# A change to a kernel

A Trainium2 kernel in raw Bass. Each change is traced through the code before it is run; then its result is given, and at the end why.

## The inputs

From the reference program:

~~~python
D_MODEL = 1024
BATCH = 1
SEQ = 512
DEPTH = 2
DEC_BATCH = 8
DEC_SEQ = 8
PAST_LEN = 4096
PAGE_SIZE = 128
EXPAND = 2
D_MIX = EXPAND * D_MODEL
D_SSD = D_MIX // 2
D_RET = D_MIX // 4
D_POOL = D_MIX // 4
SSD_HEAD_DIM = 64
SSD_HEADS = D_SSD // SSD_HEAD_DIM
SSD_GROUPS = 2
SSD_HPG = SSD_HEADS // SSD_GROUPS
SSD_STATE = 128
CONV_WIDTH = 4
CONV_DIM = D_SSD + 2 * SSD_GROUPS * SSD_STATE
SSD_CHUNK = 128
RET_HEADS = 8
RET_HEAD_DIM = D_RET // RET_HEADS
RET_CHUNK = 128
ROPE_BASE = 10000.0
POOL_WINDOWS = (2, 4, 8, 16)
POOL_GROUPS = len(POOL_WINDOWS)
POOL_GROUP_DIM = D_POOL // POOL_GROUPS
POOL_BUF = max(POOL_WINDOWS) - 1
EPS = 1e-6
IN_SIZES = (D_SSD, CONV_DIM, SSD_HEADS, D_RET, D_RET, D_RET, D_RET, D_POOL, D_POOL)
D_IN_PROJ = sum(IN_SIZES)
kernel_name = "hymba_style_ssd_retention_pool_decoder_step"
_drawn_inputs = setup_inputs
def setup_inputs(seed: int = 0) -> dict:
    key = jax.random.key(seed)
    ks = jax.random.split(key, 20)
    f32 = jnp.float32
    nrm = lambda k, s: jax.random.normal(k, s, f32)
    x_prompt = nrm(ks[0], (BATCH, SEQ, D_MODEL))
    x_sample = nrm(ks[1], (DEC_BATCH, DEC_SEQ, D_MODEL))
    state_ssm = 0.1 * nrm(ks[2], (DEPTH, DEC_BATCH, SSD_HEADS, SSD_HEAD_DIM, SSD_STATE))
    state_conv = nrm(ks[3], (DEPTH, DEC_BATCH, CONV_WIDTH - 1, CONV_DIM))
    state_ret = 0.1 * nrm(ks[4], (DEPTH, DEC_BATCH, RET_HEADS, RET_HEAD_DIM, RET_HEAD_DIM))
    state_pool = nrm(ks[5], (DEPTH, DEC_BATCH, POOL_BUF, D_POOL))
    norm_w = 1.0 + 0.02 * nrm(ks[6], (DEPTH, D_MODEL))
    w_in = nrm(ks[7], (DEPTH, D_MODEL, D_IN_PROJ)) * D_MODEL ** -0.5
    conv_w = nrm(ks[8], (DEPTH, CONV_WIDTH, CONV_DIM)) * CONV_WIDTH ** -0.5
    conv_b = 0.02 * nrm(ks[9], (DEPTH, CONV_DIM))
    dt0 = jnp.exp(jax.random.uniform(ks[10], (DEPTH, SSD_HEADS), f32, math.log(1e-3), math.log(1e-1)))
    dt_bias = dt0 + jnp.log(-jnp.expm1(-dt0))
    a_log = jnp.log(jax.random.uniform(ks[11], (DEPTH, SSD_HEADS), f32, 1.0, 16.0))
    d_skip = 1.0 + 0.1 * nrm(ks[12], (DEPTH, SSD_HEADS))
    ssd_norm_w = 1.0 + 0.02 * nrm(ks[13], (DEPTH, D_SSD))
    ret_norm_w = 1.0 + 0.02 * nrm(ks[14], (DEPTH, D_RET))
    pool_w = nrm(ks[15], (DEPTH, POOL_GROUPS, POOL_GROUP_DIM, POOL_GROUP_DIM)) * POOL_GROUP_DIM ** -0.5
    pool_scale = 1.0 + 0.1 * nrm(ks[16], (DEPTH, D_POOL))
    w_out = nrm(ks[17], (DEPTH, D_MIX, D_MODEL)) * D_MIX ** -0.5
    final_norm_w = 1.0 + 0.02 * nrm(ks[18], (D_MODEL,))
    return {"x_prompt": x_prompt, "x_sample": x_sample,
            "state_ssm": state_ssm, "state_conv": state_conv, "state_ret": state_ret, "state_pool": state_pool,
            "norm_w": norm_w, "w_in": w_in, "conv_w": conv_w, "conv_b": conv_b,
            "dt_bias": dt_bias, "a_log": a_log, "d_skip": d_skip,
            "ssd_norm_w": ssd_norm_w, "ret_norm_w": ret_norm_w,
            "pool_w": pool_w, "pool_scale": pool_scale, "w_out": w_out, "final_norm_w": final_norm_w}
def setup_inputs(seed=0):
    import zlib
    import numpy as np
    out = dict(_drawn_inputs(seed))
    spreads = {}
    factors = {'ssd_norm_w': 3.532, 'ret_norm_w': 22.563, 'final_norm_w': 8.461, 'pool_scale': 5.128}
    for name, (base, spread) in spreads.items():
        noise = np.random.default_rng([zlib.crc32(name.encode()), seed]).standard_normal(out[name].shape)
        drawn = base * np.exp(spread * noise) if base else spread * noise
        out[name] = __import__('jax').numpy.asarray(drawn.astype(out[name].dtype))
    for name, factor in factors.items():
        out[name] = (out[name] * factor).astype(out[name].dtype)
    return out
~~~

## The kernel

This version passes the check below. Parts that the changes do not touch are left out, as marked.

~~~python
# ... lines 1 to 4 stand in the diff
F32 = mybir.dt.float32
F32R = mybir.dt.float32r
ALU = mybir.AluOpType
ACT = mybir.ActivationFunctionType
P = 128
DEPTH = 2
D_MODEL = 1024
SEQ = 512
NB, NT = 8, 8
# ... lines 14 to 16 left out
KT = D_MODEL // P
HEADS = 16
HD = 64
PAIRS = HEADS // 2
GROUPS = 2
CH = 128
TILES = SEQ // CH + 1
# ... lines 24 to 26 left out
CONV_CHUNKS = 12
# ... lines 28 to 36 left out
U_GRET = U_POOL + 4
U_GPOOL = U_GRET + RP
U_Z = U_GPOOL + 4
# ... lines 40 to 47 left out
CONV_ORDER = (8, 9, 10, 11, 0, 1, 2, 3, 4, 5, 6, 7)
# ... lines 49 to 57 left out
S_RST = S_RET + 2 * TILES
S_SSD = S_RST + NB // 2
S_SST = S_SSD + 2 * TILES
S_GATE = S_SST + NB // 2
# ... lines 62 to 65 left out
POOL_SLOTS = (U_POOL, U_POOL + 1, S_SSD + 2, S_SSD + 4)
assert S_SST == U_GPOOL + 4 and S_RL + 1 < U_OUT and S_SST >= U_Z and S_GATE + PAIRS // 2 <= U_OUT
# ... lines 68 to 77 left out
    at, n = {}, 0
# ... lines 79 to 82 left out
        at[name] = (n, w)
# ... lines 84 to 88 left out
        self.eng, self.chain, self.of, self.n, self.last = eng, chain, of, 0, None
    def go(self, ins, signal=None, n=None, layer=None):
        if signal is None:
            self.n += 1
            signal, n = self.chain, self.n
        else:
            signal, n = self.of(signal, n, layer)
        ins.then_inc(signal, 1)
        self.last = (signal, n)
    def settle(self):
        if self.last is not None:
            self.eng.wait_ge(*self.last)
            self.last = None
# ... lines 102 to 105 left out
def trunk(nc: bass.Bass, a):
    with ExitStack() as ctx:
        top = [(nc.sbuf_base + 63) // 64 * 64]
        def place(name, shape, dt=F32, at=None):
            size = 4
            for d in shape[1:]:
                size *= d
            off = top[0] if at is None else at
            t = nc.alloc_sbuf_tensor_at(name, shape, dt, offset=off)
            if at is None:
                top[0] = off + (size + 31) // 32 * 32
                assert top[0] <= nc.sbuf_usable_end, (name, top[0] - nc.sbuf_usable_end)
            return t
        each = {}
        def sem(name, per_layer=0):
            s = ctx.enter_context(nc.semaphore(name))
            each[s.num] = per_layer
            return s
        def counted(now):
            def of(signal, n, layer=None):
                return signal, n + each[signal.num] * (now() if layer is None else layer)
# ... lines 127 to 130 left out
        w_lo = place("w_lo", [P, 2, KT, P], F32R)
        work = top[0]
        mix = place("mix", [P, 2, 2, 4, TOK], F32R)
# ... lines 134 to 139 stand in the diff
              for i, o in enumerate((2048, 3072, 4096, 5120, 0, 1024, 6144, 8192))]
        rw = work + 4 * 4608
        rs0 = place("ret0", [P, 2, STRIPS, RP, HD], at=work + 4 * 2048)
# ... lines 143 to 155 left out
        cvt_at = top[0]
        cvt = place("conv_out", [P, 2, PHALO])
        tmp = place("tmp", [P, 2, TOK])
# ... lines 159 to 164 stand in the diff
        hvec = place("head_vec", [HEADS, 2])
        pw = place("pool_w", [P, 4, P])
        cst = place("conv_state", [P, CONV_CHUNKS, NB, 3])
# ... lines 168 to 173 left out
        wdt_all = place("w_dt", [P, KT * DT_W + HEADS], at=tokv_at)
        wdt = wdt_all[:, 0:KT * DT_W].rearrange("p (k n) -> p k n", k=KT)
        fold = wdt_all[:, KT * DT_W:]
# ... lines 177 to 182 stand in the diff
        dt_raw, dt_e, dt_u, dt_l, dt_r, dt_s, dt_v, dt_w, reset = (xbc[0:HEADS, i, :] for i in range(9))
        cum = stk[0:HEADS, 0:TOK]
        ret_sq = (tmp[:, 0, :], tmp[:, 1, :], xbc[:, 8, :], xbc[:, 9, :])
        rstds = (rstd[:, :], ssq[:, :])
        sq_hi = [place(f"branch_square_high_{g}", [P, TOK], F32R, at=xbc_at + 4 * (TOK + SMP) * (8 + g))[:, :]
                 for g in range(GROUPS)]
        sq_lo = [place(f"branch_square_low_{g}", [P, TOK], F32R, at=(halo_at, cvt_at)[g])[:, :] for g in range(GROUPS)]
# ... lines 190 to 195 left out
        cpad = place("c_padded", [P, GROUPS, NB, 32], at=vtok_at)
        pad_eps = place("pad_eps", [P, 3])
        pad, eps = pad_eps[:, 0:2], pad_eps[:, 2:3]
        kwm = [place("k_to_end_seq_0", [P, RP * P], at=masked)[0:SMP, :],
# ... lines 200 to 204 left out
        mb = ctx.enter_context(nc.psum_tensor("misc", [P, 4, 512], F32))
# ... lines 206 to 213 left out
        def cols(t):
            return slice(t * CH, t * CH + (CH if t < TILES - 1 else SMP))
        def rows(t):
            return CH if t < TILES - 1 else SMP
        def cols_twice(t):
            return slice(t * CH, (t + 1) * CH)
        def strip(i):
            return slice(32 * i, 32 * (i + 1))
# ... lines 222 to 264 left out
        halo_used = sem("halo_used", 16)
        xbc_ok = sem("xbc_ready", CONV_CHUNKS)
        rot = sem("rotated", 2 * RP)
# ... lines 268 to 273 stand in the diff
        s_M = sem("ssd_weights", TILES)
        s_S = sem("ssd_state_sum", TILES - 1)
        s_Y = sem("ssd_y_sum", TILES)
        s_y = sem("ssd_y_read", TILES)
        s_h = sem("ssd_state", TILES - 1)
# ... lines 279 to 304 left out
        rp_out = sem("ret_state_stored", 32)
# ... lines 306 to 311 left out
        b_hi = sem("branch_squares_high", GROUPS)
        b_lo = sem("branch_squares_split", GROUPS)
        b_add = sem("branch_squares_added", PAIRS)
        b_sum = sem("branch_norm_sum", RP + GROUPS)
        b_rstd = sem("branch_rstd", RP + GROUPS)
        b_ln = sem("branch_norm_sum_read", RP + GROUPS)
# ... lines 318 to 339 left out
        chain_v, chain_a, chain_p = sem("vector_order"), sem("scalar_order"), sem("pool_order")
# ... lines 341 to 346 left out
        def _(sp):
# ... lines 348 to 351 left out
            def spread(t):
                done = cum_in[t % 2]
                if t >= 2:
                    sp.wait_ge(*of(s_Y, t - 1))
                if t < TILES - 1:
                    src = a["cum"][0:HEADS * SEQ].rearrange("(t n) -> t n", t=4)[t:t + 1, :]
                    sp.dma_start(decay[:, t % 2, :, :].rearrange("p h n -> p (h n)"),
                                 src.to_broadcast([P, HEADS * CH])).then_inc(done, 16)
                else:
                    src = a["cum"][HEADS * SEQ:].rearrange("(o h n) -> o h n", o=1, h=HEADS)
                    sp.dma_start(decay[:, t % 2, :, 0:SMP], src.to_broadcast([P, HEADS, SMP])).then_inc(done, 16)
# ... lines 363 to 365 left out
            def beside(l, s):
# ... lines 367 to 388 left out
                if s == S_RST - 1:
                    sp.wait_ge(*of(r_s, TILES - 1))
                    for e in range(2):
                        r = slice(e * HD, (e + 1) * HD)
                        sp.dma_start(a["ret_p"][l, r], rS[r, :, e * HD:(e + 1) * HD]).then_inc(rp_out, 16)
# ... lines 394 to 402 left out
                if S_SSD <= s < S_SST and (s - S_SSD) % 2 == 1:
# ... lines 404 to 406 left out
                    if t == TILES - 2:
                        sp.wait_ge(*of(s_h, TILES - 1))
                        sp.dma_start(a["ssm_p"][l], hT[:, :]).then_inc(hp_out, 16)
                        sp.wait_ge(*of(s_Y, TILES - 1))
                        load_four(l, 0)
                    if t == TILES - 1:
                        sp.wait_ge(*of(s_Y, TILES))
# ... lines 414 to 475 left out
        def _(pe):
# ... lines 477 to 510 left out
            def project_first():
                pe.wait_ge(*of(dt_w_ok, 1))
                dt_parts(0, 2)
                for step in range(KT + LAG):
# ... lines 515 to 519 left out
                    for u, k in ((1, step - LAG), (0, step)):
# ... lines 521 to 526 left out
                        elif k == (0 if u else KT // 2):
# ... lines 528 to 545 left out
            def project(u, between=None, at=KT - 1, then=None, then_at=KT):
                pe.wait_ge(*of(w_split, u + 1))
                o = u - U_OUT
                if u == 1:
                    pe.wait_ge(*of(x_new, 2 * OUT_CHUNKS, l - 1))
                elif o < 2:
                    pe.wait_ge(*of(evac, u - 1))
                else:
                    pe.wait_ge(*of(x_new, o - 1))
                for half in range(2):
                    for k in range(KT):
                        if half == 0 and u == EARLY:
                            pe.wait_ge(*of(h_lo, k + 1))
                        if half == 0 and o == 0:
                            pe.wait_ge(*of(mix_lo, k + 1))
                        if half == 0 and o == OUT_CHUNKS:
                            pe.wait_ge(*of(y_lo, k + 1))
                        mm = products(u, half, k)
                        if half * KT + k == at and between is not None:
                            between()
                        if half * KT + k == then_at and then is not None:
                            then()
                mm.then_inc(proj, 1)
# ... lines 569 to 584 left out
            def ssd_turn(t):
# ... lines 586 to 589 left out
                else:
                    pe.wait_ge(*of(s_h, t))
# ... lines 592 to 594 left out
                for g in range(GROUPS):
                    pe.matmul(mb[0:n, 2, g * P:g * P + n], xbc[:, 8 + g, cols(t)], xbc[:, 10 + g, cols(t)],
                              start=True, stop=True)
# ... lines 598 to 611 stand in the diff
                    pe.wait_ge(*of(s_ec, t))
                for j in range(PAIRS):
                    if t < TILES - 1:
# ... lines 615 to 617 left out
                    for e in range(2):
                        h = 2 * j + e
                        r = slice(e * HD, (e + 1) * HD)
                        mm = pe.matmul(dst[r, :], xdt[0:n, h * HD:(h + 1) * HD], decay[0:n, t % 2, h, 0:n],
                                       start=True, stop=not inter)
                        if inter:
                            mm = pe.matmul(dst[r, :], hT[:, h * HD:(h + 1) * HD], cdec_t[:, h, :],
                                           start=False, stop=True)
                mm.then_inc(s_Y, 1)
            def ssd_inter(q):
                if q == 0:
                    pe.wait_ge(*of(s_y, TILES))
                    pe.wait_ge(*of(s_bt, TILES))
# ... lines 631 to 633 left out
                for g in range(GROUPS):
# ... lines 635 to 643 left out
            def ssd_sums(q, g):
# ... lines 645 to 650 left out
                for i in range(STRIPS):
                    mm = pe.matmul(mb[:, i, :], bseq_[strip(i), q, g * P:(g + 1) * P],
                                   xdw[strip(i), g * 512:(g + 1) * 512], start=True, stop=True)
                mm.then_inc(hs_S, 1)
            def ret_turn(t):
# ... lines 656 to 663 left out
                for j in range(RP):
                    for e in range(2):
                        r = slice(e * HD, (e + 1) * HD)
# ... lines 667 to 673 left out
            def ret_y(t):
# ... lines 675 to 678 left out
                for j in range(RP):
                    dst = mb[:, 0, j * P:j * P + n]
                    halves_of = [(slice(e * HD, (e + 1) * HD), slice(j * P + e * HD, j * P + (e + 1) * HD))
# ... lines 682 to 690 left out
                if t < TILES - 1:
                    for j in range(RP):
                        for e in range(2):
                            r = slice(e * HD, (e + 1) * HD)
# ... lines 695 to 742 left out
            def pool_mm_(g):
                pe.wait_ge(*of(pooled_ok, g + 1))
                pe.wait_ge(*of(evac, U_GPOOL + g + 1))
                dst = acc_of(whole(l, U_GPOOL + g))
                for half in range(2):
                    mm = pe.matmul(dst[:, half, :], pw[:, g, :], halves(vT[:, g, :])[:, half, :],
                                   start=True, stop=True)
                mm.then_inc(pool_mm, 1)
# ... lines 751 to 777 left out
            for l in range(DEPTH):
# ... lines 779 to 782 left out
                for u in range(1, UNITS if l + 1 < DEPTH else UNITS - 2):
                    if U_GPOOL + 2 <= u < U_GPOOL + 6:
                        pe.wait_ge(*of(pool_out, u - U_GPOOL - 1))
                    if u == S_RST:
                        project(u, lambda: ret_inter(0), 2, lambda: ret_inter(1), KT + 1)
                    elif S_RST < u <= S_RST + 2:
                        project(u, lambda: ret_sums(u - S_RST - 1))
                    elif u == S_SST:
                        def beside():
                            pool_mm_(3)
                            ssd_inter(0)
                        project(u, beside)
                    elif u == S_SST + 1:
                        project(u, lambda: ssd_inter(1))
                        ssd_inter_turn()
                    elif u == S_SST + 2:
                        project(u, lambda: ssd_sums(0, 0))
                    elif u == S_SST + 3:
                        project(u, lambda: ssd_sums(0, 1), 2)
                        ssd_sums(1, 0)
                    elif u == S_SST + 4:
                        project(u, lambda: ssd_sums(1, 1), KT)
                    elif u == S_NORM + 3:
# ... lines 806 to 813 stand in the diff
                        dt_folded()
                    if U_GPOOL < u < U_GPOOL + 4 and (u - S_SSD) % 2 == 1:
                        pool_mm_(u - U_GPOOL - 1)
# ... lines 817 to 826 left out
                    if S_SSD <= u < S_SST:
                        t = (u - S_SSD) // 2
                        (ssd_turn if (u - S_SSD) % 2 == 0 else ssd_y)(t)
# ... lines 830 to 834 left out
        def _(eng):
# ... lines 836 to 839 left out
            def high(unit):
# ... lines 841 to 843 left out
                go(act(w_hi[:, unit % 2, :, :], w_raw[:, unit % RAW, :, :], ACT.Copy), w_hid, unit + 1, 0)
            def raw_high(j, at):
                go(act(raw_h(0, j), x[:, j, :], ACT.Copy, scale=vec[:, V_NW + j:V_NW + j + 1]), p_hi, j + 1, at)
            def split_y(j):
                eng.wait_ge(*of(y_full, j + 1))
                go(act(hin[:, 0, j, :], xbc[:, j, :], ACT.Copy), y_hi, j + 1)
            def half_high(u):
                for j in (2 * u, 2 * u + 1):
                    eng.wait_ge(*of(h_full, j + 1))
                    go(act(hin[:, 0, j, :], x[:, j, :], ACT.Copy), h_hi, j + 1)
# ... lines 854 to 862 left out
            def read_out(u):
                src = acc_of(whole(l, u))
                if u < U_CONV:
# ... lines 866 to 869 left out
                    go(act(halves(qk[:, i, :]), src, ACT.Copy, scale=1.0 if i < RP else HD ** -0.5), evac, u + 1)
                elif u < U_GRET:
# ... lines 872 to 875 left out
                    go(act(hb[:, w:w + HALF], src[:, 0, :], ACT.Copy))
                    go(act(hb[:, w + HALF:w + SEQ], src[:, 1, 0:SEQ - HALF], ACT.Copy))
                    go(act(hb[:, w + SEQ:].rearrange("p (b n) -> p b n", b=NB)[:, :, w:],
                           src[:, 1, SEQ - HALF:].rearrange("p (b n) -> p b n", b=NB), ACT.Copy), evac, u + 1)
                elif u < U_GPOOL:
                    go(act(halves(qk[:, RP + u - U_GRET, :]), src, ACT.Silu), evac, u + 1)
                elif u < U_Z:
                    i = u - U_GPOOL
# ... lines 884 to 893 left out
            def ssd_row_exps(t):
                m = decay[:, t % 2, :, :]
                eng.wait_ge(*of(cum_in[t % 2], 16 * (t // 2 + 1)))
                if t < TILES - 1:
                    if t == 1:
                        eng.wait_ge(*of(ret_free, 1))
                    else:
# ... lines 901 to 907 stand in the diff
                    go(act(els[:, :, :], ms[:, :, :, NT - 1], ACT.Exp), s_row, t)
                    eng.wait_ge(*of(ecs_in, 32))
                    go(act(ecs[:, :, :], ecs[:, :, :], ACT.Exp), ecs_ok, 1)
# ... lines 911 to 934 left out
            def ret_slot(t):
# ... lines 936 to 939 left out
                go(act(vtok[0:n, :], mb[0:n, 3, :], ACT.Copy), r_v, t + 1)
# ... lines 941 to 944 left out
            for j in range(KT):
                if j == 1:
                    eng.wait_ge(w0_in, 16)
                    go(act(w_hi[:, 0, 0:KT // 2, :], w_raw[:, 0, 0:KT // 2, :], ACT.Copy), w0_hi, 1)
                if j == 4:
                    eng.wait_ge(*of(s_raw[0], 16))
                    go(act(w_hi[:, 0, KT // 2:KT, :], w_raw[:, 0, KT // 2:KT, :], ACT.Copy), w_hid, 1, 0)
# ... lines 952 to 960 left out
            for l in range(DEPTH):
                for u in range(UNITS if l + 1 < DEPTH else UNITS - 2):
                    if u == S_SST + 1:
                        eng.wait_ge(*of(hs_I, 2))
                        go(act(itok[:, :], mb[:, 2:4, :].rearrange("p a n -> p (a n)"), ACT.Copy), hs_E, 1)
# ... lines 966 to 969 left out
                    if m >= 0:
# ... lines 971 to 978 left out
                        if l + 1 == DEPTH:
                            settle()
                            go(act(x[:, m, :], x[:, m, :], ACT.Copy, scale=T("fnw")[:, m:m + 1]))
# ... lines 982 to 987 left out
                    if u == 0:
                        eng.wait_ge(*of(dt_sum, 1))
                        go(act(halves(cvt[:, 0, 0:TOK]), mb[:, 0:2, 0:HALF], ACT.Copy), dt_part_ok, 1)
                    eng.wait_ge(*of(proj, u + 1))
                    even = S_SSD <= u < S_SST and (u - S_SSD) % 2 == 0
                    if even:
                        t = (u - S_SSD) // 2
                        if t > 0:
# ... lines 996 to 1003 stand in the diff
                        read_out(u)
                    if u < KT // 2:
                        half_high(u)
# ... lines 1007 to 1022 left out
                    if U_CONV < u <= U_POOL:
# ... lines 1024 to 1029 left out
                        go(act(xbc_two[:, k, SEQ:].rearrange("p (a b n) -> p a b n", a=2, b=NB),
                               sampled.unsqueeze(1).to_broadcast([P, 2, NB, NT]), ACT.Silu, bias=cb),
                           xbc_ok, i + 1)
                    if S_RET <= u < S_RST and (u - S_RET) % 2 == 0:
                        ret_slot((u - S_RET) // 2)
                    if S_RET <= u < S_RET + 4:
# ... lines 1036 to 1041 stand in the diff
                        ssd_clamp(t, 0, 2)
                    if u == S_RN:
                        eng.wait_ge(*of(rs_y, 1))
# ... lines 1045 to 1051 left out
                    if u == S_RL:
                        for i in range(RP):
                            eng.wait_ge(*of(ret_full, i + 1))
                            go(act(mix[:, 1, 0, i, :], qk[:, i, :], ACT.Copy), mix_hi, i + 1)
                    if S_NORM <= u < S_NORM + GROUPS:
# ... lines 1057 to 1065 left out
                        go(act(sq_hi[g], z_gate[g], ACT.Copy), b_hi, g + 1)
                    if u == S_NORM + GROUPS + 1:
                        eng.preload_act_table_set("natural_log_exp_and_others")
                        two_rstd(RP, PAIRS // GROUPS * P)
                    for j in Y_AT.get(u - S_NORM - GROUPS - 2, ()):
                        split_y(j)
            def square_half(m, half):
# ... lines 1073 to 1076 left out
                go(act(halves(x[:, m, :])[:, half, :], halves(x[:, m, :])[:, half, :], ACT.Copy,
# ... lines 1078 to 1093 left out
        def _(eng):
# ... lines 1095 to 1098 left out
            def split(unit):
                eng.wait_ge(*of(w_hid, unit + 1, 0))
                go(V.tensor_tensor(w_lo[:, unit % 2, :, :], w_raw[:, unit % RAW, :, :],
                                   w_hi[:, unit % 2, :, :].bitcast(F32), ALU.subtract), w_split, unit + 1, 0)
            def raw_low(j, at):
                eng.wait_ge(*of(p_hi, j + 1, at))
                go(V.scalar_tensor_tensor(out=raw_h(1, j), in0=x[:, j, :], scalar=v_(V_NW + j),
                                          in1=raw_h(0, j).bitcast(F32), op0=ALU.mult, op1=ALU.subtract), p_lo, j + 1, at)
            def add_square(j, at):
                eng.wait_ge(*of(sqd, j + 1, at))
                settle()
                if j == KT - 1:
                    go(V.tensor_tensor(ssq[:, :], ssq[:, :], tmp[:, j % 2, :], ALU.add), sq_all, at, 0)
                elif j == 0:
                    go(V.tensor_copy(ssq[:, :], tmp[:, j % 2, :]), sq_add, j + 1, at)
                else:
                    go(V.tensor_tensor(ssq[:, :], ssq[:, :], tmp[:, j % 2, :], ALU.add), sq_add, j + 1, at)
            def read_early(u):
# ... lines 1117 to 1121 left out
                go(V.tensor_tensor(halves(dst), src, halves(rstd[:, :]), ALU.mult), evac, u + 1)
# ... lines 1123 to 1147 left out
            def dt_part(k):
                if k == 0:
# ... lines 1150 to 1152 left out
                    go(V.scalar_tensor_tensor(out=dt_r, in0=dt_u, scalar=1.0, in1=dt_e, op0=ALU.subtract,
                                              op1=ALU.subtract))
                elif k == 2:
                    eng.wait_ge(*of(dt_s3, 1))
                    settle()
                    go(V.tensor_tensor(dt_r, dt_l, dt_r, ALU.subtract))
                    settle()
                    go(V.scalar_tensor_tensor(out=dt_r, in0=dt_raw, scalar=0.0, in1=dt_r, op0=ALU.max, op1=ALU.add))
                elif k == 3:
                    go(V.tensor_scalar(dt_v, dt_r, na[:, 0:1], -1.0, ALU.mult, ALU.mult))
                    go(V.tensor_copy(stk[32:32 + HEADS, 0:TOK], dt_r))
                    settle()
                    go(V.tensor_tensor_scan(cum, reset, dt_v, 0.0, ALU.mult, ALU.add))
                elif k == 4:
                    for q, (o, n, w) in enumerate(((0, TILES - 1, CH), (SEQ, NB, NT))):
                        cu = cum[:, o:o + n * w].rearrange("p (a b) -> p a b", a=n)
                        lastc = cu[:, :, w - 1:w].to_broadcast([HEADS, n, w])
                        i = V.tensor_tensor(dt_s[:, o:o + n * w].rearrange("p (a b) -> p a b", a=n), lastc, cu,
                                            ALU.subtract)
# ... lines 1172 to 1175 left out
                elif k == 6:
                    eng.wait_ge(*of(wl_ok, 1))
                    go(V.tensor_tensor(stk[64:64 + HEADS, 0:TOK], dt_w, dt_r, ALU.mult))
                    settle()
                    go(V.tensor_copy(gm[0:96, 0, :].rearrange("p (a n) -> p a n", a=2), stk[:, SEQ:].unsqueeze(1).to_broadcast([96, 2, SMP])), stk_ok, 1)
            def conv(i):
# ... lines 1182 to 1189 left out
                go(V.tensor_scalar(o, h[:, 3:3 + CVO], w[3], None, ALU.mult))
                for c in (2, 1, 0):
                    settle()
                    ins = V.scalar_tensor_tensor(out=o, in0=h[:, c:c + CVO], scalar=w[c], in1=o, op0=ALU.mult,
                                                 op1=ALU.add)
# ... lines 1195 to 1198 left out
            def rotate(i):
# ... lines 1200 to 1204 left out
                go(V.tensor_tensor(cvt[:, 1, 0:TOK], cvt[:, 0, 0:TOK], T("sin"), ALU.mult))
                go(V.tensor_tensor(q, q, T("cos"), ALU.mult))
                settle()
                go(V.tensor_tensor(q, q, cvt[:, 1, 0:TOK], ALU.add), rot, i + 1)
            def heads(ap, n=HEADS):
                return ap.rearrange("p (h d) -> p h d", h=n)
            def before(u):
                if U_GPOOL < u < U_GPOOL + 5:
                    pool_gate(u - U_GPOOL - 1)
# ... lines 1214 to 1218 left out
                if u == S_SST + 2:
                    ssd_decayed(4, 6)
                    ssd_add(0, 0)
                if u == S_SST + 3:
                    ssd_add(0, 1)
                if u == S_SST + 4:
                    ssd_add(1, 0)
                    ssd_add(1, 1)
            def ssd_1(t):
# ... lines 1228 to 1230 left out
                dt_b = tokv[:, t, 32:48].unsqueeze(2).to_broadcast([P, HEADS, HD])
                dw_b = tokv[:, t, 64:80].unsqueeze(2).to_broadcast([P, HEADS, HD])
                settle()
                go(V.tensor_tensor(heads(xdt[:, :]), src, dt_b, ALU.mult))
                go(V.tensor_tensor(heads(xdw[:, :]), src, dw_b, ALU.mult))
# ... lines 1236 to 1243 stand in the diff
                    m = decay[0:n, t % 2, 8 * g:8 * g + 8, 0:n]
                    ins = V.tensor_tensor(m, m, gm[0:n, g, 0:n].unsqueeze(1).to_broadcast([n, 8, n]), ALU.mult)
                    if g == 0:
# ... lines 1247 to 1249 left out
            def c_decay(t):
                eng.wait_ge(*of(s_row, t))
                settle()
                for g in range(GROUPS):
                    ins = V.tensor_tensor(cdec_t[:, 8 * g:8 * g + 8, :], cdec_t[:, 8 * g:8 * g + 8, :],
                                          xbc[:, 10 + g, cols(t)].unsqueeze(1).to_broadcast([P, 8, CH]), ALU.mult)
                    if g == 0:
# ... lines 1257 to 1280 stand in the diff
                    else:
                        src = mb[:, 2, j * SMP:(j + 1) * SMP]
                    y = xbc[:, j, cols(t)]
                    ins = V.scalar_tensor_tensor(out=y, in0=y, scalar=v_(V_DS + j), in1=src, op0=ALU.mult,
                                                 op1=ALU.add)
# ... lines 1286 to 1289 left out
            def ssd_b_seq():
                eng.wait_ge(*of(s_bt, TILES))
                settle()
                for q in range(2):
                    go(V.tensor_scalar(bseq_[:, q, :], btok[:, :, :].rearrange("p g n -> p (g n)"),
                                       T("bmask")[:, q:q + 1], None, ALU.mult), b_seq, q + 1)
            def ssd_decayed(first, end):
# ... lines 1297 to 1299 left out
                for n in range(first, end):
                    b = SEQ_OF[n]
                    go(V.tensor_tensor(heads(h0[n][:, :]), heads(h0[n][:, :]),
                                       els[:, :, b:b + 1].to_broadcast([P, HEADS, HD]), ALU.mult))
            def ssd_add(q, g):
                eng.wait_ge(*of(hs_S, 2 * q + g + 1))
                settle()
                c = slice(g * 512, (g + 1) * 512)
                for i in range(STRIPS):
                    h = h0[STRIPS * q + i]
                    ins = V.tensor_tensor(h[:, c], h[:, c], mb[:, i, :], ALU.add)
# ... lines 1311 to 1314 left out
            def ssd_sample_y():
# ... lines 1316 to 1318 left out
                for i in range(2):
                    at = slice(i * HD, (i + 1) * HD)
# ... lines 1321 to 1323 left out
                    go(V.tensor_tensor(e_i, e_i, turned, ALU.mult))
                settle()
                go(V.tensor_tensor(xbc[:, 0:8, SEQ:], xbc[:, 0:8, SEQ:], ecs[:, :, :], ALU.add), hs_y, 1)
            def ret_1(t):
# ... lines 1328 to 1335 left out
                go(V.tensor_tensor(pm, mb[0:n, 0:2, :].rearrange("p e (j n) -> p e j n", n=P)[:, :, :, 0:n],
                                   dm[0:n, :, :, 0:n], ALU.mult))
                if t == TILES - 1:
                    settle()
                    go(V.tensor_tensor(pm, pm, T("smask")[0:SMP, :].unsqueeze(1).unsqueeze(1).to_broadcast([n, 2, RP, n]),
                                       ALU.mult))
                go(V.tensor_tensor(heads(kw[0:n, :], RH), heads(mb[0:n, 2, :], RH),
                                   ed.unsqueeze(2).to_broadcast([n, RH, HD]), ALU.mult))
                settle()
                if t < TILES - 1:
                    go(V.tensor_tensor(qd[:, :, :], qk[:, 0:RP, cols(t)], T("inner").rearrange("p (j n) -> p j n", j=RP),
                                       ALU.mult), r_P, t + 1)
                else:
                    for j in range(RP):
                        ins = V.tensor_tensor(qd[:, j, 0:SMP].rearrange("p (b k) -> p b k", b=NB),
                                              qk[:, j, SEQ:].rearrange("p (b k) -> p b k", b=NB),
                                              T("inner")[:, j * CH:j * CH + NT].unsqueeze(1).to_broadcast([P, NB, NT]),
                                              ALU.mult)
# ... lines 1354 to 1357 left out
            def diag(ap, e):
                r = slice(e * HD, (e + 1) * HD)
# ... lines 1360 to 1396 left out
            def ret_decayed():
                for q in range(2):
                    st = rs0[:, q, :, :, :]
                    go(V.tensor_tensor(st, st, T("scdec").unsqueeze(1).unsqueeze(3).to_broadcast([P, STRIPS, RP, HD]),
                                       ALU.mult))
            def ret_add(q):
                eng.wait_ge(*of(rs_S, q + 1))
                settle()
                st = rs0[:, q, :, :, :].rearrange("p i j d -> p i (j d)")
# ... lines 1406 to 1437 left out
            def ret_out(i):
# ... lines 1439 to 1441 left out
                go(V.scalar_tensor_tensor(out=q, in0=q, scalar=v_(V_RN + i), in1=rstds[i % 2], op0=ALU.mult,
                                          op1=ALU.mult), b_used, i + 1)
                settle()
                go(V.tensor_tensor(q, q, qk[:, RP + i, :], ALU.mult), ret_full, i + 1)
            def mix_low(which, i):
                go(V.tensor_tensor(mix[:, which, 1, i, :], (vT, qk)[which][:, i, :],
                                   mix[:, which, 0, i, :].bitcast(F32), ALU.subtract), mix_lo, 4 * which + i + 1)
            def z_use(i):
                eng.wait_ge(*of(evac, U_Z + i + 1))
                settle()
                go(V.tensor_tensor(xbc[:, i, :], xbc[:, i, :], z_gate[i % 4], ALU.mult), g_z_used, i + 1)
# ... lines 1453 to 1458 left out
            for j in range(KT):
                if j == 1:
                    eng.wait_ge(w0_hi, 1)
                    go(V.tensor_tensor(w_lo[:, 0, 0:KT // 2, :], w_raw[:, 0, 0:KT // 2, :],
                                       w_hi[:, 0, 0:KT // 2, :].bitcast(F32), ALU.subtract), w0_lo, 1)
                if j == 4:
                    eng.wait_ge(*of(w_hid, 1, 0))
                    go(V.tensor_tensor(w_lo[:, 0, KT // 2:KT, :], w_raw[:, 0, KT // 2:KT, :],
                                       w_hi[:, 0, KT // 2:KT, :].bitcast(F32), ALU.subtract), w_split, 1, 0)
# ... lines 1468 to 1472 left out
            for l in range(DEPTH):
                for u in range(UNITS if l + 1 < DEPTH else UNITS - 2):
                    before(u)
                    even = S_SSD <= u < S_SST and (u - S_SSD) % 2 == 0
                    if even:
                        ssd_1((u - S_SSD) // 2)
# ... lines 1479 to 1482 left out
                    if o >= 0:
# ... lines 1484 to 1488 left out
                        go(V.tensor_tensor(halves(x[:, m, :]), halves(x[:, m, :]), acc_of(whole(l, u)), ALU.add),
# ... lines 1490 to 1520 left out
                        (ret_1 if (u - S_RET) % 2 == 0 else ret_2)(t)
                    if u == S_RST - 1:
                        ret_k_seq()
# ... lines 1524 to 1531 stand in the diff
                        pool(POOL_SLOTS.index(u))
                    if u == S_SST - 1:
                        ssd_b_seq()
                    if u == S_SST:
                        ssd_decayed(0, 4)
                    if u == S_SST + 1:
                        ssd_sample_y()
                    if u == S_SST + 2:
# ... lines 1540 to 1557 left out
                    if S_NORM <= u < S_NORM + GROUPS:
                        g = u - S_NORM
                        for j in range(4 * g, 4 * g + 4):
# ... lines 1561 to 1564 left out
                            else:
                                go(V.tensor_tensor(z_gate[g], z_gate[g], tmp[:, j % 2, :], ALU.add), b_add, j + 1)
# ... lines 1567 to 1570 left out
                        go(V.tensor_tensor(sq_lo[g], z_gate[g], sq_hi[g].bitcast(F32), ALU.subtract), b_lo, g + 1)
                    for j in Y_AT.get(u - S_NORM - GROUPS - 1, ()):
                        y = xbc[:, j, :]
                        eng.wait_ge(*of(b_rstd, RP + j // 4 + 1))
                        go(V.scalar_tensor_tensor(out=y, in0=y, scalar=v_(V_SN + j), in1=rstds[j // 4],
                                                  op0=ALU.mult, op1=ALU.mult), y_full, j + 1)
                    for j in Y_AT.get(u - S_NORM - GROUPS - 2, ()):
                        eng.wait_ge(*of(y_hi, j + 1))
                        go(V.tensor_tensor(hin[:, 1, j, :], xbc[:, j, :], hin[:, 0, j, :].bitcast(F32),
                                           ALU.subtract), y_lo, j + 1)
            def x_of(m, half):
# ... lines 1582 to 1585 left out
                go(V.tensor_tensor(xh, xh, acc_of(whole(DEPTH - 1, UNITS - KT + m))[:, half, :], ALU.add), x_half, n)
            def square_of(half):
                s_h = halves(ssq[:, :])[:, half, :]
                eng.wait_ge(sq_half, 2 * half + 1)
                settle()
                go(V.tensor_tensor(s_h, s_h, halves(tmp[:, KT % 2, :])[:, half, :], ALU.add), add_half, half + 1)
            def out_of(first, end, half):
# ... lines 1593 to 1595 left out
                r = halves(rstd[:, :])[:, half, :].unsqueeze(1).to_broadcast([P, 2, HALF])
                for i in range(first, end):
                    two = x[:, 2 * i:2 * i + 2, half * HALF:(half + 1) * HALF]
                    go(V.tensor_tensor(two, two, r, ALU.mult), f_ok, 4 * half + i + 1)
# ... lines 1600 to 1610 left out
        def _(eng):
# ... lines 1612 to 1615 left out
            def fill(i):
                conv_ = i < CONV_CHUNKS
                w, end = (3, HALO) if conv_ else (PB, PHALO)
                st = cst[:, CONV_ORDER[i], :, :] if conv_ else pst[:, i - CONV_CHUNKS, :, :]
# ... lines 1620 to 1789 left out
~~~

## The check

Each version is built for the chip and then run in the instruction-level simulator with its race detector on. The run must end, and the outputs must be finite and agree with the reference within bounds. A version can fail by a data race, a semaphore race, a deadlock, NaN or inf, wrong values, a read of memory that it has not written, or a refusal by the build. The simulator fills memory that was never written with NaN and refuses most reads of bytes that still belong to an earlier tile.

## Change 1, to the kernel above

~~~diff
--- before.py
+++ after.py
@@ -1,4 +1,5 @@
 from contextlib import ExitStack
+import functools
 import numpy as np
 import concourse.bass as bass
 from concourse import mybir
@@ -134,6 +135,7 @@
         decay = place("decay", [P, 2, HEADS, CH], at=work)
         cdec_t = place("c_decayed", [P, HEADS, CH], at=work + 4 * 4096)
         xdt = place("xdt", [P, HEADS * HD], at=work + 4 * 6144)
+        xdw_lo = place("xdt_to_end_low", [P, HEADS * HD], F32R, at=work + 4 * 7168)
         xdw = place("xdt_to_end", [P, HEADS * HD], at=work + 4 * 7168)
         hT = place("ssm_state", [P, HEADS * HD], at=work + 4 * 8192)
         h0 = [place(f"h0_{i}", [P, HEADS * HD], at=work + 4 * o)
@@ -159,6 +161,7 @@
         two_at = top[0]
         ssq = place("ssq", [P, TOK])
         rstd = place("rstd", [P, TOK])
+        xdw_hi = place("xdt_to_end_high", [P, HEADS * HD], F32R, at=two_at)
         itok = place("sample_inter_tok", [P, HEADS * HD], at=two_at)
         tab = place("tab", [P, TAB_N])
         vec = place("vec", [P, V_N])
@@ -177,6 +180,7 @@
         gm = place("scores", [P, GROUPS, CH])
         btok = place("b_tok", [P, GROUPS, P])
         masked = top[0]
+        btok_2 = place("b_tok_high_low", [P, 2, GROUPS * P], F32R, at=masked)
         bseq_ = place("b_tok_seq", [P, 2, GROUPS * P])
         el = place("exp_last", [P, HEADS])
         els = place("exp_last_sample", [P, HEADS, NB])
@@ -268,6 +272,9 @@
         sT = sem("ssd_turned", TILES)
         s_xdt = sem("ssd_xdt", TILES)
         s_bt = sem("ssd_b_tok", TILES)
+        s_elu = sem("ssd_decay_used", TILES - 2)
+        s_xhi = sem("ssd_to_end_high", TILES - 1)
+        s_xlo = sem("ssd_to_end_split", TILES - 1)
         s_exp = sem("ssd_exps", TILES)
         s_row = sem("ssd_row_exps", TILES - 1)
         s_ec = sem("ssd_c_decayed", TILES - 2)
@@ -598,14 +605,18 @@
                 for g in range(GROUPS):
                     mm = pe.transpose(mb[:, 3, g * P:(g + 1) * P], xbc_two[:, 8 + g, cols_twice(t)], ident)
                 mm.then_inc(sT, 1)
+            def ssd_states(t):
+                pe.wait_ge(*of(s_xlo, t + 1))
+                for g in range(GROUPS):
+                    b, c = slice(g * P, (g + 1) * P), slice(g * 512, (g + 1) * 512)
+                    pe.matmul(mb[:, g, :], btok_2[:, 0, b], xdw_hi[:, c], start=True, stop=False)
+                    pe.matmul(mb[:, g, :], btok_2[:, 0, b], xdw_lo[:, c], start=False, stop=False)
+                    mm = pe.matmul(mb[:, g, :], btok_2[:, 1, b], xdw_hi[:, c], start=False, stop=True)
+                mm.then_inc(s_S, 1)
             def ssd_y(t):
                 n = rows(t)
                 pe.wait_ge(*of(s_xdt, t + 1))
                 pe.wait_ge(*of(s_bt, t + 1))
-                if t < TILES - 1:
-                    for g in range(GROUPS):
-                        mm = pe.matmul(mb[:, g, :], btok[:, g, :], xdw[:, g * 512:(g + 1) * 512], start=True, stop=True)
-                    mm.then_inc(s_S, 1)
                 pe.wait_ge(*of(s_M, t + 1))
                 inter = 0 < t < TILES - 1
                 if inter:
@@ -806,8 +817,12 @@
                         project(u, lambda: (ssd_norm_sum(0), ssd_norm_sum(1)), 4)
                     elif u == S_RN + 2:
                         project(u, lambda: (ret_norm_sum(2), ret_norm_sum(3)), KT + KT // 2)
-                    elif U_GPOOL < u < U_GPOOL + 4 and (u - S_SSD) % 2 == 0:
-                        project(u, lambda: pool_mm_(u - U_GPOOL - 1))
+                    elif S_SSD < u < S_SST and (u - S_SSD) % 2 == 0:
+                        sums = functools.partial(ssd_states, (u - S_SSD) // 2 - 1)
+                        if U_GPOOL < u < U_GPOOL + 4:
+                            project(u, sums, 4, functools.partial(pool_mm_, u - U_GPOOL - 1), KT - 1)
+                        else:
+                            project(u, sums, 4)
                     elif u > 1 or l:
                         project(u)
                     if u == 2:
@@ -901,7 +916,7 @@
                         eng.wait_ge(*of(s_Y, t))
                     go(act(cdec_t[:, :, :], m, ACT.Exp))
                     if t > 1:
-                        eng.wait_ge(*of(s_h, t))
+                        eng.wait_ge(*of(s_elu, t - 1))
                     go(act(el[:, :], m[:, :, CH - 1], ACT.Exp), s_row, t)
                 else:
                     ms = m[:, :, 0:SMP].rearrange("p h (b k) -> p h b k", b=NB)
@@ -996,8 +1011,11 @@
                             ssd_clamp(t, 1, 2)
                             eng.wait_ge(*of(s_S, t))
                         eng.wait_ge(*of(sT, t + 1))
-                        go(act(btok[:, :, :], mb[:, 3, 0:256].rearrange("p (g n) -> p g n", g=2), ACT.Copy),
-                           s_bt, t + 1)
+                        if t < TILES - 1:
+                            go(act(btok_2[:, 0, :], mb[:, 3, 0:256], ACT.Copy), s_bt, t + 1)
+                        else:
+                            go(act(btok[:, :, :], mb[:, 3, 0:256].rearrange("p (g n) -> p g n", g=2), ACT.Copy),
+                               s_bt, t + 1)
                         if t > 0:
                             ssd_decay(t)
                     if EARLY <= u < U_OUT:
@@ -1036,6 +1054,9 @@
                         ssd_clamp(0, u - S_RET, 4)
                     if u == S_RET + 4:
                         ssd_decay(0)
+                    if even and t < TILES - 1:
+                        eng.wait_ge(*of(s_xdt, t + 1))
+                        go(act(xdw_hi[:, :], xdw[:, :], ACT.Copy), s_xhi, t + 1)
                     if S_SSD <= u < S_SST - 1 and not even:
                         t = (u - S_SSD) // 2 + 1
                         ssd_row_exps(t)
@@ -1236,8 +1257,15 @@
                 mask = (T("causal") if t < TILES - 1 else T("smask")[0:SMP, :])
                 go(V.tensor_tensor(gm[0:n, :, 0:n], mb[0:n, 2, 0:256].rearrange("p (g n) -> p g n", g=2)[:, :, 0:n],
                                    mask.unsqueeze(1).to_broadcast([n, GROUPS, n]), ALU.mult), s_xdt, t + 1)
+            def ssd_low(t):
+                eng.wait_ge(*of(s_xhi, t + 1))
+                settle()
+                go(V.tensor_tensor(xdw_lo[:, :], xdw[:, :], xdw_hi[:, :].bitcast(F32), ALU.subtract), s_xlo, t + 1)
             def ssd_weights(t):
                 n = rows(t)
+                if t < TILES - 1:
+                    eng.wait_ge(*of(s_bt, t + 1))
+                    go(V.tensor_tensor(btok_2[:, 1, :], mb[:, 3, 0:256], btok_2[:, 0, :].bitcast(F32), ALU.subtract))
                 eng.wait_ge(*of(s_exp, t + 1))
                 settle()
                 for g in range(GROUPS):
@@ -1257,24 +1285,24 @@
                         go(ins)
                     else:
                         go(ins, s_ec, t)
+            def ssd_state(t):
+                eng.wait_ge(*of(s_S, t + 1))
+                st = mb[:, 0:2, :].rearrange("p a n -> p (a n)")
+                if t == 0:
+                    eng.wait_ge(*of(rp_out, 32))
+                settle()
+                if t == 0:
+                    go(V.tensor_copy(hT[:, :], st), s_h, 1)
+                else:
+                    go(V.tensor_tensor(hT[:, :], hT[:, :], st, ALU.add), s_h, t + 1)
             def ssd_2(t):
                 n = rows(t)
-                if t < TILES - 1:
-                    eng.wait_ge(*of(s_S, t + 1))
-                    st = mb[:, 0:2, :].rearrange("p a n -> p (a n)")
-                    if t == 0:
-                        eng.wait_ge(*of(rp_out, 32))
-                        settle()
-                        go(V.tensor_copy(hT[:, :], st), s_h, 1)
-                    else:
-                        eng.wait_ge(*of(s_Y, t + 1))
-                        settle()
-                        go(V.tensor_tensor(heads(hT[:, :]), heads(hT[:, :]),
-                                           el[:, :].unsqueeze(2).to_broadcast([P, HEADS, HD]), ALU.mult))
-                        settle()
-                        go(V.tensor_tensor(hT[:, :], hT[:, :], st, ALU.add), s_h, t + 1)
+                eng.wait_ge(*of(s_Y, t + 1))
+                if 0 < t < TILES - 1:
                     settle()
-                eng.wait_ge(*of(s_Y, t + 1))
+                    go(V.tensor_tensor(heads(hT[:, :]), heads(hT[:, :]),
+                                       el[:, :].unsqueeze(2).to_broadcast([P, HEADS, HD]), ALU.mult), s_elu, t)
+                settle()
                 for j in range(PAIRS):
                     if t < TILES - 1:
                         src = mb[:, 2 + j // 4, (j % 4) * P:(j % 4) * P + n]
@@ -1524,8 +1552,12 @@
                     if S_SSD <= u < S_SST:
                         t = (u - S_SSD) // 2
                         (ssd_weights if even else ssd_2)(t)
+                        if even and t < TILES - 1:
+                            ssd_low(t)
                         if (u - S_SSD) % 2 == 1 and t + 1 < TILES - 1:
                             c_decay(t + 1)
+                        if not even and t < TILES - 1:
+                            ssd_state(t)
                     if U_CONV <= u < U_POOL:
                         conv(u - U_CONV)
                     if u in POOL_SLOTS:
~~~

### Trace

1. Hunks in order.
   - `functools` is imported.
   - `xdw_lo` (F32R) is placed at `work + 4 * 7168`, the bytes of `xdw`.
   - `xdw_hi` (F32R, 4096 bytes) goes at `two_at`, over `ssq`/`rstd`.
   - `btok_2` (2048 bytes) goes at `masked`, over `bseq_` and `kwm[0]`.
   - New semaphores: `s_elu` (3 per layer), `s_xhi` (4), `s_xlo` (4).
   - PE: the state matmuls leave `ssd_y` and become `ssd_states`, three products per group into mb banks 0 and 1, issued inside `project` of even units.
   - ACT: `el` waits `s_elu`; B is copied to `btok_2[:, 0]` for t<4; `xdw_hi` is made.
   - DVE: `ssd_low`, the low half of B, and `ssd_state` split from `ssd_2`.

2. Placement of units. `S_SST = S_SSD + 10`, and the assert gives `U_GPOOL = S_SST - 4 = S_SSD + 6`, so `U_POOL = S_SSD - 2`. The new branch `S_SSD < u < S_SST` on even u catches S_SSD+2, +4, +6, +8, giving `ssd_states(0)` to `ssd_states(3)`. Only +8 is also in `U_GPOOL < u < U_GPOOL + 4`, where `pool_mm_(1)` runs at step 7, its former step. The odd units +7 and +9 keep `pool_mm_(0)` and `pool_mm_(2)` after the project. All four states are computed once.

3. Semaphore counts. `s_S`: 4 increments, declared TILES-1 = 4. `s_xhi`, `s_xlo`: t=0..3, 4 each. `s_elu`: `if 0 < t < TILES - 1` gives t=1,2,3, which is 3. `s_h`: 1, 2, 3, 4. `ssd_row_exps(2)` waits `s_elu` 1 and `(3)` waits 2. Each of the new semaphores has one incrementing engine. No layer offset drifts.

4. Trip t=0. At even S_SSD, PE projects, then `ssd_turn(0)`. ACT copies bank 3 into `btok_2[:, 0]`, `s_bt` 1. DVE `ssd_1(0)` writes `xdt`, `xdw`, `gm`, `s_xdt` 1. ACT then waits `s_xdt` 1 and writes `xdw_hi`, `s_xhi` 1. DVE `ssd_weights(0)` waits `s_bt` 1, subtracts into `btok_2[:, 1]`, and settles. `ssd_low(0)` waits `s_xhi` 1, gives `s_xlo` 1. PE `ssd_states(0)` at step 4 of project(S_SSD+2) waits `s_xlo` 1. The low half of B is covered too: `settle()` in `ssd_weights` waits for its chain increment before the later DVE instruction signals `s_xlo`. ACT's high half is covered through DVE's `s_bt` wait.

5. Is `xdw_lo` over `xdw` a hazard? `V.tensor_tensor(xdw_lo, xdw, xdw_hi.bitcast(F32), ALU.subtract)` writes each element at the address it reads. The overlap is exact rather than shifted, and a two-source op has no two-port split in the Trainium skill's VectorE page. ACT's earlier read of `xdw` ended by `s_xhi`. The operation is sound.

6. Reuse at t=1. DVE `ssd_1(1)` overwrites `xdw` only after `ssd_state(0)` waited `s_S` 1, the end of the matmuls reading `xdw_lo`. ACT overwrites `btok_2[:, 0]` and `xdw_hi` after `eng.wait_ge(*of(s_S, t))`. DVE overwrites `btok_2[:, 1]` after `s_bt` 2, which follows that same ACT wait. The trip at t=3 has the same pattern, with `s_S` 3.

7. PSUM banks 0 and 1. States(t) write them after `s_xlo`, hence after `ssd_1(t)` read the turned x. `ssd_turn(t+1)` writes them after `pe.wait_ge(*of(s_h, t))` with its own index, i.e. after `ssd_state(t)` has read the sum. `ssd_y` writes banks 2 and 3, so leaving the states open across it has no clash. Each bank has one group: start True, then two products, the last with stop True. Interleaved projection products go to another PSUM tensor.

8. Bank 3 has a new DVE reader. ACT's read ended at `s_bt`. PE's y products into bank 3 wait `s_M` t+1, signalled after the settle in `ssd_weights`. ACT, DVE and PE are therefore serialized on that bank, as the PSUM page's bank-by-quadrant rule demands. One operand is PSUM and one SBUF, which is legal on VectorE.

9. State values. For t=1, `ssd_2(1)` waits `s_Y` 2, so the inter products have finished with the old `hT`, then multiplies by `el`. `ssd_state(1)` settles and adds. The result is still `hT*el + sum`. `el` is overwritten for t=2 only after `s_elu` 1, its last read. `ssd_turn(2)` waits `s_h` 2 before `ssd_y(2)` reads `hT`. At t=0 the copy still waits `rp_out`.

10. Can DVE block PE? At odd S_SSD+2t+1, `ssd_state(t)` waits for step 4 of project(S_SSD+2t+2). That project needs `s_xlo` t+1 (given in the previous even trip), `evac`, `w_split` and, at +8, `pool_out` 1. `pool_gate(0)` is called in `before(S_SSD + 7)`, ahead of `ssd_state(3)`. `evac` comes from ACT at even S_SSD+2t, after waits already met. The calls to `split` and `high` inside the loops are left out. `project` at S_SSD+2t+2 needs `split` of that unit before the end of the previous DVE trip; nothing printed puts it later. `c_decay(t+1)` waits `s_row`, and ACT waits `s_elu` t, given in `ssd_2(t)` earlier: no cycle.

11. Sync queue. At s = S_SSD+7 it waits `s_h` 4, which now needs project(S_SSD+8). The weight loads of that unit are on left-out lines. `w_raw` is a ring `RAW` deep, its use implies loads ahead, and no printed line shows a cycle.

12. `two_at` region. `ssq` and `rstd` end 4608 bytes on, so 4096 fit. Are they live at S_SSD..S_SSD+8? `read_early` serves units before EARLY; `ret_sq` uses `xbc[:, 8]` and `xbc[:, 9]`, which `ssd_turn(4)` still reads as B, so the retention norm must come later. `itok` is written at S_SST+1 after `hs_I`, later on PE than states(3). No live overlap is visible.

13. `masked` region. `kwm[0]` is read by `ret_sums` at units up to S_RST+2, and ACT first writes `btok_2` after `proj` of S_SSD = S_RST+4. `bseq_` is written after `s_bt` 5, which ACT gives only after `s_S` 4, so states(3) have read `btok_2`. `btok` is still filled at t=4 for `ssd_b_seq`.

14. Arithmetic and legality. High and low halves are written as F32R by ACT and DVE, the form used for `w_hi`/`w_lo`. Three products drop only low times low. Output is 512 columns, one bank.

15. Weighing. No fault follows from the printed lines. The riskiest new access is the late `ssd_states` write into banks 0 and 1, closed by `s_xlo` before and `s_h` after. The remaining risk is a cycle through the left-out weight pipeline. The forecast is a pass.

Verdict before the run: it passes the check (chance of passing: 85 in 100).

### Result

The version passed the check. It also gave the right result on a Trainium2 chip.

## Why change 1 passed

A near version failed with a data race:

~~~text
PsumBankConflict: PSUM bank conflict (core 0): PE WRITE(misc) and the earlier DVE READ(misc) both use PSUM bank 7, partitions 0-31, and nothing orders them: the earlier instruction is DVE instruction #230 and engine PE is only synchronized with DVE instructions through #229.
Prior Instruction I-9997 : DVE TensorTensor wait:S[ssd_b_tok]>=1 out=[dt.float32r@b_tok_high_low_97_set+256:[[512, 128], [1, 256]]] in=[dt.float32@misc_set+1536:[[2048, 128], [1, 256]], dt.float32@b_tok_high_low_97_set:[[512, 128], [1, 256]]] op=AluOpType.subtract  update:S[vector_order]++1
[cut]
~~~

From that version to this one:

~~~diff
--- before.py
+++ after.py
@@ -1259,6 +1259,4 @@
                                    mask.unsqueeze(1).to_broadcast([n, GROUPS, n]), ALU.mult), s_xdt, t + 1)
             def ssd_low(t):
-                eng.wait_ge(*of(s_bt, t + 1))
-                go(V.tensor_tensor(btok_2[:, 1, :], mb[:, 3, 0:256], btok_2[:, 0, :].bitcast(F32), ALU.subtract))
                 eng.wait_ge(*of(s_xhi, t + 1))
                 settle()
@@ -1266,4 +1264,7 @@
             def ssd_weights(t):
                 n = rows(t)
+                if t < TILES - 1:
+                    eng.wait_ge(*of(s_bt, t + 1))
+                    go(V.tensor_tensor(btok_2[:, 1, :], mb[:, 3, 0:256], btok_2[:, 0, :].bitcast(F32), ALU.subtract))
                 eng.wait_ge(*of(s_exp, t + 1))
                 settle()
~~~

The easiest place to break is bank 3 of `mb`. For t < 4 the DVE now reads B there a second time, in `btok_2[:, 1, :], mb[:, 3, 0:256]`, and the PE's `ssd_y(t)` soon writes pairs 4 to 7 of y into the same bank.

In `ssd_y` the PE waits for `s_xdt`, `s_bt` and `s_M`, and for t = 1 to 3 also for `s_ec`. The first comes from a DVE instruction before the new read, the second from ACT, and `s_ec` t from `c_decay(t)` in the DVE trip before, so only `s_M` can cover it. In this version the subtract stands in `ssd_weights` before `settle()`, so the later weight products, which by all signs carry `s_M`, follow its completion.

The near version ran the subtract in `ssd_low`, after `ssd_weights`. The message names that read, at `misc_set+1536` (3 × 512, bank 3 of `mb`, PSUM bank 7), as DVE #230, while the PE is synchronized only through #229. That #229 carries `s_M` is likely, since its line is left out. The PE instruction is cut; a y product of `ssd_y` is likely.

The deciding rule comes from the message and the Trainium skill's PSUM page: two engines on one bank and quadrant must be ordered. The rest holds too: `s_xlo` precedes the state sums, `s_S` their read and the reuse of the operands, and `s_h` the next turn.

The trace in hindsight. The forecast was right. Step 8 decided it: it named the new DVE reader of bank 3 and closed it through `settle()` and `s_M`, exactly the edge missing in the near version. Its "signalled after the settle in `ssd_weights`" rested on a left-out line; the near version's message supports it.

Step 7 leaned on the left-out source of `ssd_1`, step 10 on "after waits already met", step 11 on the unseen weight loads, and steps 12 and 13 on unseen uses of `two_at` and `masked`. The pass settles these doubts for the simulator: no cycle through the weight pipeline and no live overlap was met. The chip run gave the right result as well.

To carry over. When a change adds a second reader of a PSUM bank, check that the semaphore the next writer of that bank waits for is incremented after the new read has completed, not merely on the same engine before or near it.
